# A change to a kernel

A Trainium2 kernel in raw Bass. Each change is traced through the code before it is run; then its result is given, and at the end why.

## The inputs

From the reference program:

~~~python
D_MODEL = 1024
BATCH = 1
SEQ = 1024
DEPTH = 1
N_MIXERS = 3
PLE_DIM = 256
EPS = 1e-6
ATTN_HEADS = 16
ATTN_KV_HEADS = 4
ATTN_HEAD_DIM = 64
WINDOW = 128
ATTN_BLOCK = 128
CONV_WIDTH = 31
SSM_EXPAND = 2
SSM_D_INNER = SSM_EXPAND * D_MODEL
SSM_HEAD_DIM = 64
SSM_HEADS = SSM_D_INNER // SSM_HEAD_DIM
SSM_GROUPS = 8
SSM_STATE = 128
SSM_CONV = 4
SSM_CHUNK = 128
MLP_HIDDEN = 4 * D_MODEL
kernel_name = "hybrid_swa_conformer_ssd_trunk"
~~~

The reference program's inputs, by name, type and shape:

~~~text
x: float32 [1, 1024, 1024]
p: float32 [1, 1, 1024, 256]
mix_norm_g: float32 [1, 1024]
mlp_norm_g: float32 [1, 1024]
ple_norm_g: float32 [1, 1024]
a_wqkv: float32 [1, 1024, 1536]
a_q_norm_g: float32 [1, 64]
a_k_norm_g: float32 [1, 64]
a_sinks: float32 [1, 16]
a_wo: float32 [1, 1024, 1024]
b_w_pw1: float32 [0, 1024, 2048]
b_b_pw1: float32 [0, 2048]
b_w_dw: float32 [0, 31, 1024]
b_b_dw: float32 [0, 1024]
b_ln_g: float32 [0, 1024]
b_ln_b: float32 [0, 1024]
b_w_pw2: float32 [0, 1024, 1024]
b_b_pw2: float32 [0, 1024]
c_w_in: float32 [0, 1024, 6176]
c_w_conv: float32 [0, 4, 4096]
c_b_conv: float32 [0, 4096]
c_dt_bias: float32 [0, 32]
c_A_log: float32 [0, 32]
c_D: float32 [0, 32]
c_norm_g: float32 [0, 2048]
c_w_out: float32 [0, 2048, 1024]
m_w1: float32 [1, 1024, 4096]
m_w2: float32 [1, 4096, 1024]
ple_w_proj: float32 [1, 256, 1024]
ple_w_gate: float32 [1, 1024, 1024]
~~~

## The kernel

This version passes the check below. Parts that the changes do not touch are left out, as marked.

~~~python
from contextlib import ExitStack
import concourse.bass as bass
from concourse import mybir
F32 = mybir.dt.float32
F32R = mybir.dt.float32r
U32 = mybir.dt.uint32
ALU = mybir.AluOpType
ACT = mybir.ActivationFunctionType
AX = mybir.AxisListType
P = 128
BANK = 512
EPS = 1e-6
WARM_UP = 26
HI, LO = 0, 1
PASSES = ((HI, HI), (HI, LO), (LO, HI))
# ... lines 16 to 30 left out
def trunk_layer(nc, x, x_turned, p_turned, head_cols, mlp_g, ple_g, wqkv, sinks, wo, w1, w2, w_proj, w_gate, out):
    T, D = x.shape
    H = sinks.shape[0]
    HD = wo.shape[0] // H
    QKV = wqkv.shape[1]
    KV = (QKV // HD - H) // 2
    G = H // KV
# ... lines 38 to 44 left out
    assert (KT, NB, G, KV, HD, NG, PT, NC) == (8, 8, 4, 4, 64, 8, 2, 2)
# ... lines 46 to 53 left out
    with ExitStack() as ctx:
        def sem(name):
            return ctx.enter_context(nc.semaphore(name))
        def sb(name, shape, dt, where=ctx):
            return where.enter_context(nc.sbuf_tensor(name, shape, dt))
# ... lines 59 to 86 left out
        nmax = sb("nmax", [P, 2, G], F32)
        rmax = sb("rmax", [P, 2, G], F32)
        denom = sb("denom", [P, 2, G], F32)
        rden = sb("rden", [P, 2, G], F32)
# ... lines 91 to 98 left out
        qT = sb("qT", [P, H, P], F32R, in_a)
        kT = sb("kT", [P, 2, KV, 2, P], F32R, in_a)
# ... lines 101 to 105 left out
        probs = sb("probs", [P, 2, G, P + 2], F32, in_a)
# ... lines 107 to 131 left out
        xT_of = ((xT[:, HI], xT[:, LO]), (xT1_hi[:], xT1_lo[:]))
# ... lines 133 to 186 left out
        pair = [ctx.enter_context(nc.psum_tensor(f"pair{i}", [P, 2, BANK], F32)) for i in range(4)]
        ps = [pair[i // 2][:, i % 2, :] for i in range(8)]
# ... lines 189 to 194 left out
        tsum = [WA_f[:, j, LO] for j in range(4)]
# ... lines 196 to 218 left out
        def summed_by(g, i):
            return 4 * (g - 1) + i
        def copied_by(g, name):
            order = ("z11", "z12", "z22") if g == 1 else ("z11", "z22", "z12")
            return 3 * (g - 1) + order.index(name) + 1
        def joined_after(q):
            g, i = group_of(q)
            if g == 1 and i in (1, 3):
                return ("z12", 1) if i == 1 else (None, 0)
            return {3: ("z12", 1), 4: ("z22", 2), 5: ("z11", 3), 6: ("z21", 4)}.get(i, (None, 0))
        raw2 = [wo_raw[:, k, :] for k in RAW2_WB]
        raw2 += [emb[:].rearrange("p b n -> p (b n)")[:, 0:D], emb[:].rearrange("p b n -> p (b n)")[:, D:2 * D],
                 act_buf[:].rearrange("p a n -> p (a n)")]
        R2 = len(raw2)
        def landed(n):
            return 16 * (n // R2 + 1) + (16 if n % R2 < len(RAW2_WB) else 0)
        def row_kept(b):
            return 16 * (3 if b < 2 else 2)
        units = []
        unit_of = {}
        for t in range(STEPS):
            for what in range(2 if PRODUCTS[t // NG][2] is None else 3):
                unit_of[t, what] = len(units)
                units.append((t, what))
        sums_of = [t for t in range(STEPS) if PRODUCTS[t // NG][2] is not None]
        def joined(t):
            return sums_of.index(t) + 1
        def operand(t, which, s):
            k0, n0 = ((0, 1), (0, 0), (1, 1), (1, 0))[t % 4]
            return uT[:, s, 4 * k0 + 2 * which:4 * k0 + 2 * which + 2, n0 * BANK:(n0 + 1) * BANK]
        def unit(t, what):
            return raw2[unit_of[t, what] % R2].rearrange("p (k n) -> p k n", k=2)
        posts = [(j, m, i) for j in range(len(PRODUCTS)) for m in range(4) for i in range(len(PRODUCTS[j][4]))]
        def post_tile(n):
            j, m, i = posts[n]
            r, c, op = PRODUCTS[j][4][i]
            return 4 * r + m, c, op
        def posted_by(b):
            return max(n for n in range(len(posts)) if post_tile(n)[0] == b) + 1
        def posts_until(j):
            return sum(1 for x in posts if x[0] <= j)
        pv_bank = ps[7]
        def proj_bank(X, b, par):
            if X == "q8" and isinstance(b, int) and b == 0:
# ... lines 263 to 269 stand in the diff
        x_in = sem("x_in")
        row_moved = [sem(f"row_moved{i}") for i in range(8)]
        ring_in = [sem(f"ring_in{i}") for i in range(2)]
        emb_in = sem("emb_in")
        out_done = sem("out_done")
        ident_ready = sem("ident_ready")
        half_ready = sem("half_ready")
        zeros_ready = sem("zeros_ready")
        dist_step = sem("dist_step")
        current_ready = sem("current_ready")
        bias_first = sem("bias_first")
        bias_full = sem("bias_full")
        w_hi = sem("w_hi")
        w_split = sem("w_split")
        wb_in = [sem(f"wb_in{k}") for k in range(KT)]
        wo_hi = sem("wo_hi")
        wo_lo = sem("wo_lo")
        x_squared = sem("x_squared")
        x_var = sem("x_var")
        x_rstd = sem("x_rstd")
        x_eps = sem("x_eps")
        columns_in = sem("columns_in")
        gq_ready = sem("gq_ready")
        xt_first = sem("xt_first")
        xt_in = sem("xt_in")
        x_scaled = sem("x_scaled")
        xT_hi = sem("xT_hi")
        xT_ready = sem("xT_ready")
        projected = {X: sem(f"{X}_projected") for X in PARTS}
        squared = {X: sem(f"{X}_squared") for X in PARTS}
        summed = {X: sem(f"{X}_summed") for X in PARTS}
        var_ready = {X: sem(f"{X}_var_ready") for X in PARTS}
        rstd_ready = {X: sem(f"{X}_rstd_ready") for X in PARTS}
        normed = {X: sem(f"{X}_normed") for X in PARTS}
        turned = {X: sem(f"{X}_turned") for X in PARTS}
        T_hi = {X: sem(f"{X}_T_hi") for X in PARTS}
        T_ready = {X: sem(f"{X}_T_ready") for X in PARTS}
        k_shifted = sem("k_shifted")
        v_staged = sem("v_staged")
        v_diffed = sem("v_diffed")
        dv_moved = sem("dv_moved")
        v_hi = sem("v_hi")
        v_ready = sem("v_ready")
        scores_ready = sem("scores_ready")
        wrapped = sem("wrapped")
# ... lines 315 to 379 left out
        def stand(eng, s, value):
            eng.wait_ge(s, value)
            if not isinstance(value, int):
                eng.sem_inc(passed, 1)
        def wait(eng, s, value):
            if not isinstance(value, int) or value > 0:
                eng.wait_ge(s, value)
# ... lines 387 to 402 left out
        def q_rows(odd, s):
            return slice(HD, P) if odd != (s == LO) else slice(0, HD)
        def q_heads(X, odd):
            at = 0 if X == "q0" else H // 2
            return slice(at + odd, at + H // 2, 2)
        def out_bank(b, odd, c):
            return ps[6] if isinstance(b, int) and (b, c) == (1, 0) else ps[2 * odd + c]
        last_pieces = ((7, slice(0, BANK // 2)), (6, slice(BANK // 2, BANK)))
# ... lines 411 to 414 left out
        def b_banks(odd):
            return (ps[6], ps[7]) if odd else (ps[4], ps[5])
# ... lines 417 to 419 left out
        def _(sp):
# ... lines 421 to 579 left out
            for s in range(NB * NC):
                c, b = piece_of(s)
                for i, (_, cols) in enumerate(last_pieces if s == NB * NC - 1 else ((0, slice(0, BANK)),)):
                    sp.wait_ge(out_ready, s + 1 + i)
                    there = slice(c * BANK + cols.start, c * BANK + cols.stop)
# ... lines 585 to 587 left out
        def _(pool):
# ... lines 589 to 594 left out
            def row_norm(squares, var_sem, rstd_sem, b):
                stand(pool, squares, b + 1)
# ... lines 597 to 599 left out
            def x_norm(b):
                stand(pool, x_squared, b + 1)
                pool.tensor_scalar(row_var[:], row_ssq[:], 1.0 / D, EPS, ALU.mult, ALU.add).then_inc(x_var, 1)
                pool.wait_ge(x_var, b + 1)
                pool.tensor_tensor(row_rstd[:], row_var[:], half[:, 0:1], ALU.pow).then_inc(x_rstd, 1)
                pool.tensor_scalar(row_eps[:], row_var[:], EPS, 1.0, ALU.mult, ALU.mult).then_inc(x_eps, 1)
                stand(pool, x_eps, b + 1)
            def scale_x(b):
                pool.wait_ge(xt_in, 16 * b + 16)
                pool.wait_ge(columns_in, 16)
                pool.tensor_tensor(xt[:], xt[:], mix_col.unsqueeze(2).to_broadcast([P, KT, P]),
                                   ALU.mult).then_inc(x_scaled, 1)
            def head_norm(X, b):
                stand(pool, summed[X], b + 1)
                pool.tensor_scalar(var[X][:], ssq[X][:], 1.0 / HD, row_eps[:], ALU.mult, ALU.add).then_inc(var_ready[X], 1)
                pool.wait_ge(var_ready[X], b + 1)
                pool.tensor_tensor(rstd[X][:], var[X][:], half[:, 0:NH[X]], ALU.pow).then_inc(rstd_ready[X], 1)
            pool.memset(kT[:].bitcast(F32), 0.0).then_inc(zeros_ready, 1)
            pool.memset(vprev[:], 0.0).then_inc(zeros_ready, 1)
            pool.memset(current[:], 1.0).then_inc(current_ready, 1)
            pool.wait_ge(current_ready, 1)
            pool.affine_select(out=current[:], in_=current[:], compare_op=ALU.is_ge, fill=0.0,
                               base=0, pattern=[[-1, P]], channel_multiplier=1).then_inc(current_ready, 1)
            pool.iota(dist[:], pattern=[[-1, 2 * P]], base=P, channel_multiplier=1,
                      allow_small_or_imprecise_dtypes=True).then_inc(dist_step, 1)
            pool.wait_ge(dist_step, 1)
            pool.affine_select(out=dist[:], in_=dist[:], compare_op=ALU.is_ge, fill=0.0,
                               base=P, pattern=[[-1, 2 * P]], channel_multiplier=1).then_inc(dist_step, 1)
            pool.wait_ge(dist_step, 2)
            pool.affine_select(out=dist[:], in_=dist[:], compare_op=ALU.is_ge, fill=0.0,
                               base=-1, pattern=[[1, 2 * P]], channel_multiplier=-1).then_inc(dist_step, 1)
            pool.wait_ge(dist_step, 3)
            pool.tensor_tensor(dist[:, 0:P], dist[:, 0:P], dist[:, P:2 * P], ALU.add).then_inc(dist_step, 1)
            pool.wait_ge(dist_step, 4)
            pool.affine_select(out=dist[:, P:2 * P], in_=dist[:, P:2 * P], compare_op=ALU.is_ge, fill=-1e3 * MASKED,
                               base=0, pattern=[[-1, P]], channel_multiplier=1).then_inc(dist_step, 1)
            pool.wait_ge(dist_step, 5)
            def bias_of(h, cols, ready):
                slope = 2.0 ** (-8.0 * (h + 1) / H)
                pool.tensor_scalar(bias[:, h, :], dist[:, cols], -slope, 1.0, ALU.mult, ALU.mult).then_inc(ready, 1)
            for h in range(H):
                if h == 11:
                    scale_x(1)
                    x_norm(0)
                    head_norm("k", 0)
                if h == 14:
                    head_norm("q0", 0)
                bias_of(h, slice(P, 2 * P), bias_first)
# ... lines 648 to 654 stand in the diff
                stand(pool, v_diffed, b + 1)
                if not (isinstance(b, int) and b == 0):
                    stand(pool, pv_done, 4 * b)
                copy(vz[:, 0, HI, :], vprev[:]).then_inc(dv_moved, 1)
            def keep_v(b):
                stand(pool, v_ready, 2 * b + 2)
                copy(vprev[:], vnext[:]).then_inc(dv_moved, 1)
            def mask_probs(t):
                stand(pool, pT_hi, t + 1)
                pool.affine_select(out=pT[:, HI, 0, :], in_=pT[:, HI, 1, :].bitcast(F32), compare_op=ALU.is_gt, fill=0.0,
                                   base=0, pattern=[[0, G], [-1, P]], channel_multiplier=1).then_inc(pT_masked, 1)
                stand(pool, pT_ready, t + 1)
                pool.affine_select(out=pT[:, LO, 0, :], in_=pT[:, LO, 1, :].bitcast(F32), compare_op=ALU.is_gt, fill=0.0,
                                   base=0, pattern=[[0, G], [-1, P]], channel_multiplier=1).then_inc(pT_masked, 1)
            def place_sinks(n, j):
                t, i = 4 * n + j, j % 2
                if not isinstance(t, int) or t >= 2:
                    stand(pool, exps_done, t - 1)
                pool.tensor_scalar(probs[:, i, :, P], sink[:, G * j:G * j + G], 1.0, 1.0, ALU.mult,
                                   ALU.mult).then_inc(sink_placed, 1)
            def body(n, last=False):
                head_norm("q8", n)
                place_sinks(n, 1)
                mask_probs(4 * n - 1)
                if not last:
                    x_norm(n + 1)
                    if not (isinstance(n, int) and n == NB - 2):
                        scale_x(n + 2)
                place_sinks(n, 2)
                dv_hi_part(n)
                mask_probs(4 * n)
                if not last:
                    head_norm("q0", n + 1)
                    keep_v(n)
                place_sinks(n, 3)
                if not last:
                    head_norm("k", n + 1)
                mask_probs(4 * n + 1)
                if not last:
                    shift_k(n + 1)
                    place_sinks(n + 1, 0)
                mask_probs(4 * n + 2)
            pool.wait_ge(consts_in, 16)
            place_sinks(0, 0)
            place_sinks(0, 1)
            head_norm("q8", 0)
            for j in range(GROUPS):
                if j == 3:
                    shift_k(1)
                pool.wait_ge(biased, G * (j + 1))
                for r in range(G):
                    bias_of(G * j + r, slice(0, P), bias_full)
# ... lines 707 to 732 left out
        def _(act):
            def hi_unit(u, kind, k, free=()):
                for s, v in free:
                    wait(act, s, v)
# ... lines 737 to 742 left out
                dst = split_to(kind, k, HI)
                nc.scalar.activation(dst, shaped(raw, dst), ACT.Copy).then_inc(w_hi, 1)
# ... lines 745 to 748 left out
            def x_squares(b):
                act.wait_ge(x_in, 16 * (b + 1))
                wait(act, x_rstd, b)
                nc.scalar.activation(xn[:], xb[:], ACT.Square, accum_out=row_ssq[:]).then_inc(x_squared, 1)
            def xT_hi_part(b, par):
                act.wait_ge(x_scaled, b + 2)
                if not (isinstance(b, int) and b == 1):
                    act.wait_ge(projected["q8"], b - 1)
                nc.scalar.activation(xT_of[par][HI], xt[:], ACT.Copy).then_inc(xT_hi, 1)
            def first_xT_hi(hf):
                act.wait_ge(x_scaled, hf + 1)
                nc.scalar.activation(xT[:, HI, 4 * hf:4 * hf + 4, :], xt[:, 4 * hf:4 * hf + 4, :],
                                     ACT.Copy).then_inc(xT_hi, 1)
            def part_squares(X, b, par):
                act.wait_ge(projected[X], b + 1)
                if isinstance(b, int) and b == 0:
                    if X == "q0":
                        act.wait_ge(turned["k"], 1)
                    if X == "q8":
                        act.wait_ge(summed["q0"], 1)
                elif X == "q0":
                    act.wait_ge(summed["q8"], b)
                elif X == "k":
                    act.wait_ge(summed["q0"], b + 1)
                else:
                    act.wait_ge(turned["k"], b + 1)
                cols = NH[X] * HD
                nc.scalar.activation(kn[:, 0:cols], proj_bank(X, b, par)[:, 0:cols], ACT.Square).then_inc(squared[X], 1)
            def stage_v(b, par):
                act.wait_ge(projected["k"], b + 1)
                wait(act, v_ready, 2 * b)
                wait(act, dv_moved, 2 * b)
                act.wait_ge(x_rstd, b + 1)
                nc.scalar.activation(vnext[:], proj_bank("k", b, par)[:, KV * HD:2 * KV * HD], ACT.Copy,
                                     scale=row_rstd[:]).then_inc(v_staged, 1)
            def v_hi_part(b):
                act.wait_ge(v_staged, b + 1)
                wait(act, pv_done, 4 * b)
                nc.scalar.activation(vz[:, 1, HI, :], vnext[:], ACT.Copy).then_inc(v_hi, 1)
            def k_hi_part(b, par):
                act.wait_ge(turned["k"], b + 1)
                if isinstance(b, int) and b == 0:
                    act.wait_ge(zeros_ready, 1)
                wait(act, k_shifted, b)
                nc.scalar.activation(kT[:, HI, :, 1, :], proj_bank("k", b, par)[:].rearrange("p (a n) -> p a n", a=KV),
# ... lines 794 to 800 stand in the diff
            def exps(n, j):
                t, i = 4 * n + j, j % 2
                act.wait_ge(nmax_ready, t + 1)
                act.wait_ge(sink_placed, t + 1)
                for r in range(G):
                    row = probs[:, i, r, 0:P + 1]
                    ex = nc.scalar.activation(row, row, ACT.Exp, bias=nmax[:, i, r:r + 1],
                                              accum_out=denom[:, i, r:r + 1])
                ex.then_inc(exps_done, 1)
            def pT_hi_part(t, odd):
                act.wait_ge(probs_turned, t + 1)
                wait(act, pv_done, t)
                nc.scalar.activation(pT[:, HI, 1, :], pT_bank[odd][:], ACT.Copy).then_inc(pT_hi, 1)
            def attention_out(n, j):
                t = 4 * n + j
                act.wait_ge(w_split, U_W1)
                act.wait_ge(pv_done, t + 1)
                mine = slice(HD * (j % 2), HD * (j % 2 + 1))
                flat = RES[:].rearrange("p b n -> p (b n)")
                for odd in range(2):
                    moved = nc.scalar.activation(flat[odd * HD:(odd + 1) * HD, bass.ds(n * D + j * 2 * P, 2 * P)],
                                                 pv_bank[mine, odd * 2 * P:(odd + 1) * 2 * P], ACT.Copy)
                moved.then_inc(attended, 1)
            def before(n, j, lag):
                return (n, j - lag) if j >= lag else (n - 1, j - lag + GROUPS)
            def last_part(n, j):
                t = 4 * n + j
                if j == 0:
                    wo_hi_unit(1)
                    exps(n, j)
                    pT_hi_part(t - 1, (j - 1) % 2)
                    attention_out(n - 1, 2)
                    q_hi_part("q8", n, 0)
                    q_hi_part("q8", n, 1)
                    wo_hi_unit(2)
                    wo_hi_unit(3)
                    return
                if j == 2:
                    oT_hi_half(1, 0)
                pT_hi_part(t - 1, (j - 1) % 2)
                attention_out(*before(n, j, 2))
                if j == 1:
                    v_hi_part(n)
# ... lines 844 to 937 left out
            def h_squares(b, summed_sem, base, bb):
                act.wait_ge(attended, NB * GROUPS)
                wait(act, uT_done, 2 * bb)
                stand(act, summed_sem, base + 2 * b + 2)
# ... lines 942 to 950 left out
            def step(b, odd, last=False):
# ... lines 952 to 954 left out
                uT_hi_part(b - 2, b - 2, b_banks(odd))
# ... lines 956 to 994 left out
            def take(q):
# ... lines 996 to 999 left out
                y, z = pair[2 if g % 2 == 1 else 3], pair[0]
# ... lines 1001 to 1095 left out
            def gate(q):
# ... lines 1097 to 1102 left out
                if c in (0, 3):
                    wait(act, out_ready, q - 1)
# ... lines 1105 to 1202 left out
        def _(dve):
            def lo_unit(u, kind, k):
                raw = ring[:, k % 2, :]
                dst, top = split_to(kind, k, LO), split_to(kind, k, HI)
# ... lines 1207 to 1209 left out
                nc.vector.tensor_tensor(dst, shaped(raw, dst), top.bitcast(F32), ALU.subtract).then_inc(w_split, 1)
            def xT_lo_part(b, par):
                dve.wait_ge(xT_hi, b + 2)
                nc.vector.tensor_tensor(xT_of[par][LO], xt[:], xT_of[par][HI].bitcast(F32),
# ... lines 1214 to 1219 left out
            def first_xT_lo(hf):
                dve.wait_ge(xT_hi, hf + 1)
                nc.vector.tensor_tensor(xT[:, LO, 4 * hf:4 * hf + 4, :], xt[:, 4 * hf:4 * hf + 4, :],
# ... lines 1223 to 1229 left out
            def head_scale(X, b, par):
                dve.wait_ge(rstd_ready[X], b + 1)
                if X == "k":
                    dve.wait_ge(v_staged, b + 1)
                cols = NH[X] * HD
                if X != "k":
                    wait(dve, turned[X], b)
                    nc.vector.tensor_tensor(
                        heads[X].rearrange("p (h d) -> p h d", d=HD),
                        proj_bank(X, b, par)[:, 0:cols].rearrange("p (h d) -> p h d", d=HD),
                        rstd[X][:].unsqueeze(2).to_broadcast([P, NH[X], HD]), ALU.mult).then_inc(normed[X], 1)
                    return
                nc.vector.tensor_tensor(
                    heads[X].rearrange("p (h a d) -> p h a d", a=2, d=HD),
                    proj_bank(X, b, par)[:, 0:cols].rearrange("p (h d) -> p h d", d=HD).unsqueeze(2)
                    .to_broadcast([P, NH[X], 2, HD]),
                    rstd[X][:].unsqueeze(2).unsqueeze(3).to_broadcast([P, NH[X], 2, HD]), ALU.mult
                ).then_inc(normed[X], 1)
            def k_lo_part(b, par):
                dve.wait_ge(T_hi["k"], b + 1)
                nc.vector.scalar_tensor_tensor(
                    out=kT[:, LO, :, 1, :], in0=proj_bank("k", b, par)[:].rearrange("p (a n) -> p a n", a=KV),
                    scalar=gk_col, in1=kT[:, HI, :, 1, :].bitcast(F32), op0=ALU.mult,
                    op1=ALU.subtract).then_inc(T_ready["k"], 1)
            def q_lo_part(X, b, odd):
                high, low = q_rows(odd, HI), q_rows(odd, LO)
                dve.wait_ge(T_hi[X], 2 * b + (1 + odd))
                nc.vector.scalar_tensor_tensor(
                    out=qT[low, q_heads(X, odd), :], in0=turn_bank[high, :].rearrange("p (a n) -> p a n", a=G),
                    scalar=gq_s[high, :], in1=qT[high, q_heads(X, odd), :].bitcast(F32), op0=ALU.mult,
                    op1=ALU.subtract).then_inc(T_ready[X], 1)
            def v_diff(b):
                dve.wait_ge(v_staged, b + 1)
                if isinstance(b, int) and b == 0:
                    dve.wait_ge(zeros_ready, 2)
                wait(dve, dv_moved, 2 * b)
                nc.vector.tensor_tensor(vprev[:], vprev[:], vnext[:], ALU.subtract).then_inc(v_diffed, 1)
            def v_lo_part(b):
                dve.wait_ge(v_hi, b + 1)
                nc.vector.tensor_tensor(vz[:, 1, LO, :], vnext[:], vz[:, 1, HI, :].bitcast(F32),
                                        ALU.subtract).then_inc(v_ready, 1)
                dve.wait_ge(dv_moved, 2 * b + 1)
                nc.vector.tensor_tensor(vz[:, 0, LO, :], vprev[:], vz[:, 0, HI, :].bitcast(F32),
                                        ALU.subtract).then_inc(v_ready, 1)
            def add_bias(n, j, first):
                t, i = 4 * n + j, j % 2
# ... lines 1276 to 1285 stand in the diff
                            dve.wait_ge(bias_first, G * (j + 1))
                        else:
                            dve.wait_ge(bias_full, G * (j + 1))
                        wait(dve, probs_turned, t - 1)
# ... lines 1290 to 1296 stand in the diff
                                               in1=nsink[:, G * j:G * j + G], op0=ALU.mult,
                                               op1=ALU.min).then_inc(nmax_ready, 1)
            def invert(n, j):
                t, i = 4 * n + j, j % 2
                dve.wait_ge(exps_done, t + 1)
                nc.vector.reciprocal(rden[:, i, :], denom[:, i, :]).then_inc(rden_ready, 1)
            def scale_probs(n, j):
                t, i = 4 * n + j, j % 2
                dve.wait_ge(rden_ready, t + 1)
                nc.vector.tensor_tensor(probs[:, i, :, 0:P], probs[:, i, :, 0:P],
                                        rden[:, i, :].unsqueeze(2).to_broadcast([P, G, P]),
                                        ALU.mult).then_inc(probs_ready, 1)
            def pT_lo_part(t, odd):
                dve.wait_ge(pT_hi, t + 1)
                nc.vector.tensor_tensor(pT[:, LO, 1, :], pT_bank[odd][:], pT[:, HI, 1, :].bitcast(F32),
                                        ALU.subtract).then_inc(pT_ready, 1)
            def last_part(n, j):
                t = 4 * n + j
                if j == 0:
                    add_bias(n, j, False)
                    wo_lo_unit(1)
                    head_scale("q8", n, 1)
                    pT_lo_part(t - 1, (j - 1) % 2)
                    v_diff(n)
                if j == 1:
                    q_lo_part("q8", n, 0)
                    q_lo_part("q8", n, 1)
                    add_bias(n, j, False)
                    pT_lo_part(t - 1, (j - 1) % 2)
                    v_lo_part(n)
                    wo_lo_unit(2)
                    wo_lo_unit(3)
                if j == 2:
                    add_bias(n, j, False)
                    oT_lo_half(1, 0)
                    pT_lo_part(t - 1, (j - 1) % 2)
                    wo_lo_unit(4)
                if j == 3:
                    add_bias(n, j, False)
                    pT_lo_part(t - 1, (j - 1) % 2)
                    wo_lo_unit(5)
                invert(n, j)
                scale_probs(n, j)
                if j == 3:
# ... lines 1341 to 1386 left out
            def wo_lo_unit(k):
                dve.wait_ge(wo_hi, k + 1)
                nc.vector.tensor_tensor(wo_s[:, LO, k, :], wo_raw[:, k, :], wo_s[:, HI, k, :].bitcast(F32),
                                        ALU.subtract).then_inc(wo_lo, 1)
            def oT_lo_half(b, hf):
                dve.wait_ge(oT_hi, 2 * b + (hf + 1))
                nc.vector.tensor_tensor(oT[:, hf, LO, :], flat[:, bass.ds(b * D + hf * BANK, BANK)],
# ... lines 1394 to 1431 left out
            def add_attention(b, odd):
# ... lines 1433 to 1435 left out
                for c in range(NC):
                    nc.vector.tensor_tensor(flat[:, bass.ds(b * D + c * BANK, BANK)], out_bank(b, odd, c)[:],
# ... lines 1438 to 1443 left out
            def uT_lo_part(b, bb, banks):
                for hf in range(2):
                    dve.wait_ge(uT_hi, 2 * bb + (hf + 1))
                    nc.vector.tensor_tensor(uT[:, LO, 4 * hf:4 * hf + 4, bass.ds(b * P, P)],
# ... lines 1448 to 1450 left out
            def step(b, odd, last=False):
# ... lines 1452 to 1454 left out
                add_attention(b, odd)
                uT_lo_part(b - 2, b - 2, b_banks(odd))
# ... lines 1457 to 1480 left out
            def t1_second():
                dve.wait_ge(t_step, 1)
                nc.vector.tensor_tensor(tsum[T1], tsum[T1], u(LO, 0, 1), ALU.add).then_inc(t_step, 1)
            def t1_third():
                dve.wait_ge(t_step, 2)
                nc.vector.tensor_tensor(tsum[T1], tsum[T1], u(LO, 0, 0), ALU.subtract).then_inc(t_sum, 1)
# ... lines 1487 to 1489 left out
            def t2_second():
                dve.wait_ge(t_step, 3)
                nc.vector.tensor_tensor(tsum[T2], tsum[T2], u(LO, 1, 1), ALU.add).then_inc(t_sum, 1)
# ... lines 1493 to 1495 left out
            def t3_second():
                dve.wait_ge(t_step, 5)
                nc.vector.tensor_tensor(tsum[T3], tsum[T3], u(LO, 0, 0), ALU.subtract).then_inc(t_sum, 1)
# ... lines 1499 to 1501 left out
            def t4_second():
                dve.wait_ge(t_step, 5)
                nc.vector.tensor_tensor(tsum[T4], tsum[T4], u(LO, 1, 0), ALU.add).then_inc(t_sum, 1)
            def t_lo_part(j):
                dve.wait_ge(t_hi, j + 1)
                nc.vector.tensor_tensor(t_s[:, j, LO], tsum[j], t_s[:, j, HI].bitcast(F32),
                                        ALU.subtract).then_inc(t_ready, 1)
            def a_sum_part(g, i):
                if i not in (1, 2, 3, 4):
                    return
                dst = a_source(g, i)
                if i == 1:
                    dve.wait_ge(w1_in[g % 2], 32 * ((g + 1) // 2))
                    add = nc.vector.tensor_tensor(dst, w1_quadrant(g, 0, 1), w1_quadrant(g, 1, 1), ALU.add)
                if i == 2:
                    dve.wait_ge(a_sum, summed_by(g, 1))
                    add = nc.vector.tensor_tensor(dst, a_source(g, 1), w1_quadrant(g, 0, 0), ALU.subtract)
                if i == 3:
                    dve.wait_ge(a_sum, summed_by(g, 2))
                    add = nc.vector.tensor_tensor(dst, w1_quadrant(g, 1, 0), a_source(g, 2), ALU.subtract)
                if i == 4:
                    if g == 1:
                        dve.wait_ge(z_ready, 8)
                    add = nc.vector.tensor_tensor(dst, w1_quadrant(g, 0, 0), w1_quadrant(g, 0, 1), ALU.subtract)
# ... lines 1526 to 1534 left out
            def a_lo_part(q):
                g, i = group_of(q)
                dve.wait_ge(a_hi, q + 1)
                nc.vector.tensor_tensor(a_slot[q % 4][:, LO], a_source(g, i), a_slot[q % 4][:, HI].bitcast(F32),
                                        ALU.subtract).then_inc(a_ready, 1)
            def join_chains(q):
# ... lines 1541 to 1545 left out
                y, z, x = pair[2 if g % 2 == 1 else 3], pair[0], pair[1]
# ... lines 1547 to 1553 left out
                if g == 1 and name == "z12":
                    nc.vector.tensor_tensor(buf, pair[3][:], buf, ALU.add).then_inc(z12_part, 1)
# ... lines 1556 to 1591 left out
            def op_lo_part(t):
                for which in range(2):
                    dve.wait_ge(op_hi, 2 * t + which + 1)
                    nc.vector.tensor_tensor(operand(t, which, LO), unit(t, which), operand(t, which, HI).bitcast(F32),
# ... lines 1596 to 1664 left out
            def post(n):
# ... lines 1666 to 1672 left out
                cols = slice(c * BANK, (c + 1) * BANK)
                bank = ps[4 * (posts[n][0] % 2) + posts[n][1]]
                nc.vector.tensor_tensor(RES[:, b, cols], RES[:, b, cols], bank[:], op).then_inc(posted, 1)
            def uT_lo_part_d(i):
                for hf in range(2):
                    dve.wait_ge(uT_hi, 2 * (NB + i) + (hf + 1))
                    there = u_late[:, :, 4 * hf:4 * hf + 4, i * P:(i + 1) * P]
                    nc.vector.tensor_tensor(there[:, LO], d_banks(i)[hf][:].rearrange("p (k n) -> p k n", k=4),
# ... lines 1681 to 1715 left out
            def add_gated(s):
                c, b = piece_of(s)
                cols = slice(c * BANK, (c + 1) * BANK)
                dve.wait_ge(sig_ready, s + 1)
                if s == NB * NC - 1:
                    for i, (at, half_cols) in enumerate(last_pieces):
# ... lines 1722 to 1725 left out
                        res_cols = slice(c * BANK + half_cols.start, c * BANK + half_cols.stop)
# ... lines 1727 to 1740 left out
            def form(name):
# ... lines 1742 to 1757 left out
                x, y, op = {"T1": lambda: (b12, b11, ALU.subtract), "T2": lambda: (b22, gate_raw["T1"], ALU.subtract),
# ... lines 1759 to 1761 left out
                            "S3": lambda: (there, part("A11", LO), ALU.add),
                            "S2": lambda: (gate_raw["A22"], gate_raw["S3"], ALU.subtract),
                            "S4_first": lambda: (part("A12", HI), there, ALU.subtract),
                            "S4": lambda: (there, part("A12", LO), ALU.add)}[name]()
                nc.vector.tensor_tensor(there, x, y, op).then_inc(gate_sum, 1)
            def gate_lo_part(name):
# ... lines 1768 to 1770 left out
                nc.vector.tensor_tensor(gate_operand(name, LO), gate_raw[name], gate_operand(name, HI).bitcast(F32),
# ... lines 1772 to 1781 left out
            def eT_lo_part(k):
                dve.wait_ge(eT_hi, k + 1)
                nc.vector.tensor_tensor(eT[:, LO, k, :], emb_row(k), eT[:, HI, k, :].bitcast(F32),
# ... lines 1785 to 1835 left out
        def _(pe):
            def project_first(X, *parts):
                w, at = {"k": (wq_kv, 0), "q0": (wq_q, 0), "q8": (wq_q, BANK)}[X]
                for m, unit_k in parts:
# ... lines 1840 to 1842 left out
                    if m == HI:
                        pe.wait_ge(w_hi, u + 1)
                    else:
                        pe.wait_ge(w_split, u + 1)
                    for kt in (2 * unit_k, 2 * unit_k + 1):
                        for s in (HI, LO) if m == HI else (HI,):
                            mm = nc.tensor.matmul(proj_bank(X, 0, 0)[:], xT[:, s, kt, :], w[:, m, kt, at:at + BANK],
                                                  start=(m == HI and kt == 0 and s == HI), stop=(m == LO and kt == KT - 1))
                if parts[-1] == (LO, KT // 2 - 1):
                    mm.then_inc(projected[X], 1)
            def project(X, b, par, kts=range(KT)):
                if kts[0] == 0:
                    pe.wait_ge(xT_ready, b + 2)
                    if X == "q0":
                        pe.wait_ge(T_ready["k"], b)
                    if X == "k":
                        pe.wait_ge(normed["q8"], b)
                    if X == "q8":
                        pe.wait_ge(normed["q0"], b + 1)
                w, at = {"k": (wq_kv, 0), "q0": (wq_q, 0), "q8": (wq_q, BANK)}[X]
                for kt in kts:
                    for i, (s, m) in enumerate(PASSES):
                        mm = nc.tensor.matmul(proj_bank(X, b, par)[:], xT_of[par][s][:, kt, :], w[:, m, kt, at:at + BANK],
                                              start=(kt == 0 and i == 0), stop=(kt == KT - 1 and i == 2))
                if kts[-1] == KT - 1:
                    mm.then_inc(projected[X], 1)
            def turn_k(b, par):
                pe.wait_ge(normed["k"], b + 1)
                for v in range(KV):
                    mm = nc.tensor.transpose(proj_bank("k", b, par)[:, v * P:(v + 1) * P], kn[:, v * P:(v + 1) * P], ident[:])
                mm.then_inc(turned["k"], 1)
            def turn_q(X, b):
                pe.wait_ge(normed[X], b + 1)
                if X == "q8":
                    pe.wait_ge(T_ready["q0"], 2 * b + 2)
                else:
                    wait(pe, T_ready["q8"], 2 * b)
                for a in range(4):
                    mm = nc.tensor.transpose(turn_bank[:, a * P:(a + 1) * P],
                                             heads[X][:, a * P:(a + 1) * P], ident[:])
                mm.then_inc(turned[X], 1)
            def scores(n, j):
                t = 4 * n + j
# ... lines 1886 to 1898 stand in the diff
                wait(pe, pT_ready, t - 1)
                for r in range(G):
                    mm = nc.tensor.transpose(pT_bank[j % 2][:, pos(r) * P:(pos(r) + 1) * P],
                                             probs[:, j % 2, r, 0:P], ident[:])
                mm.then_inc(probs_turned, 1)
            def weigh_values(n, j):
                t = 4 * n + j
                pe.wait_ge(pT_ready, t + 1)
                pe.wait_ge(v_ready, 2 * n + 1)
                wait(pe, attended, t)
                done = 0
                for kt in (1, 0):
                    if kt == 0:
                        pe.wait_ge(pT_masked, 2 * t + 2)
                        pe.wait_ge(v_ready, 2 * n + 2)
                    for s, m in PASSES:
                        at = 2 * HD * (j // 2)
                        mm = nc.tensor.matmul(pv_bank[:], vz[:, kt, s, at:at + 2 * HD], pT[:, m, kt, :],
                                              start=(done == 0), stop=(done == 5))
                        done += 1
                mm.then_inc(pv_done, 1)
            def before(n, j, lag):
                return (n, j - lag) if j >= lag else (n - 1, j - lag + GROUPS)
            def body(n, par, first=False, last=False):
                for j in range(GROUPS):
                    scores(n, j)
                    if j == 0 and last:
                        project_out(0, False, ks=range(0, 1), cs=range(0, 1))
                    if j == 0 and not last:
                        if first:
                            project_first("q8", (HI, 3), (LO, 2), (LO, 3))
                        else:
                            project("q8", n, par, kts=Q8_TAIL)
                        project("q0", n + 1, 1 - par, kts=range(0, 4))
                    if j == 1:
                        if not last:
                            project("q0", n + 1, 1 - par, kts=range(4, KT))
                        turn_q("q8", n)
                        if not last:
                            project("k", n + 1, 1 - par, kts=range(0, 2))
                    if j == 2 and not last:
                        project("k", n + 1, 1 - par, kts=range(2, KT))
                    if j == 3 and not last:
# ... lines 1942 to 1958 left out
            def project_out(b, odd, ks=range(KT), cs=range(NC)):
# ... lines 1960 to 1968 left out
                wait(pe, h_added, 2 * b - 2)
                for k in ks:
# ... lines 1971 to 1975 left out
                    for c in cs:
                        for i, (s, m) in enumerate(PASSES):
                            mm = nc.tensor.matmul(out_bank(b, odd, c)[:], oT[:, hf, s, k % 4 * P:(k % 4 + 1) * P],
                                                  wo_s[:, m, k, c * BANK:(c + 1) * BANK],
                                                  start=(k == 0 and i == 0), stop=(k == KT - 1 and i == 2))
                    if k % 4 == 3 and NC - 1 in cs:
                        mm.then_inc(wo_half, 1)
# ... lines 1983 to 1987 left out
            project_first("k", (HI, 0), (HI, 1), (LO, 0), (HI, 2), (LO, 1), (HI, 3), (LO, 2), (LO, 3))
            project_first("q0", (HI, 0), (HI, 1), (LO, 0), (LO, 1), (HI, 2), (HI, 3), (LO, 2), (LO, 3))
            turn_k(0, 0)
            project_first("q8", (HI, 0), (HI, 1), (LO, 0), (HI, 2), (LO, 1))
# ... lines 1992 to 2005 left out
            def turn_h(b, bb, banks):
# ... lines 2007 to 2010 left out
                wait(pe, uT_ready, 2 * bb - 2)
                for hf in range(2):
                    for k in range(4):
                        kt = 4 * hf + k
                        mm = nc.tensor.transpose(banks[hf][:, k * P:(k + 1) * P], hn[:, kt * P:(kt + 1) * P], ident[:])
                    mm.then_inc(uT_done, 1)
            def step(b, odd):
                project_out(b, odd)
                turn_h(b - 2, b - 2, b_banks(odd))
# ... lines 2020 to 2024 left out
            for i in range(2 * MT):
# ... lines 2026 to 2034 left out
                wait(pe, z_squared, i - 3)
                for kt in range(KT):
                    for q, (s, r) in enumerate(PASSES):
                        mm = nc.tensor.matmul(ps[i % 4][:], w1_s[:, s, kt, m * P:(m + 1) * P],
                                              uT[:, r, kt, th * BANK:(th + 1) * BANK],
                                              start=(kt == 0 and q == 0), stop=(kt == KT - 1 and q == 2))
                mm.then_inc(z_ready, 1)
# ... lines 2042 to 2049 left out
            def product(q):
# ... lines 2051 to 2054 left out
                if i == 0:
# ... lines 2056 to 2059 left out
                    wait(pe, zq_ready, 4 * (g - 2))
                if i in (1, 5) and g == 1:
                    pe.wait_ge(z_squared, 8)
                if i == 1:
                    wait(pe, z_added, 3 * (g - 2) + (2 if g == 2 else 1))
                if i in (2, 4) or (i == 3 and g > 1):
                    pe.wait_ge(z_copied, copied_by(g, {2: "z11", 3: "z22", 4: "z12"}[i]))
                if i == 5:
                    wait(pe, z_added, 3 * (g - 2) + 3)
                if i == 6:
                    pe.wait_ge(z_added, 3 * (g - 1) + 2)
                chain = {1: pair[0], 3: pair[3] if g == 1 else pair[0], 5: pair[1]}.get(i, pair[2 if g % 2 == 1 else 3])
                opens, closes = i in (0, 1, 5) or (g == 1 and i == 3), i in (3, 5, 6) or (g == 1 and i == 1)
                for m in range(2):
                    for k in range(4):
                        for n, (s, r) in enumerate(PASSES):
                            mm = nc.tensor.matmul(chain[:, m, :], a_slot[q % 4][:, s, k, m * P:(m + 1) * P],
                                                  right(i)(r)[:, k, :], start=(opens and k == 0 and n == 0),
                                                  stop=(closes and k == 3 and n == 2), skip_group_check=True)
                mm.then_inc(prod_done, 1)
            for q in range(NP):
                product(q)
            def contract(t):
# ... lines 2083 to 2089 left out
                for m in range(4):
                    for k in range(2):
                        for n, (s, r) in enumerate(PASSES):
                            mm = nc.tensor.matmul(ps[4 * (j % 2) + m][:], operand(t, 0, s)[:, k, m * P:(m + 1) * P],
                                                  operand(t, 1, r)[:, k, :], start=(g == 0 and k == 0 and n == 0),
                                                  stop=(g == NG - 1 and k == 1 and n == 2), skip_group_check=True)
                mm.then_inc(step_done, 1)
            def turn_d(i):
# ... lines 2098 to 2107 left out
                for hf in range(2):
                    for k in range(4):
                        kt = 4 * hf + k
                        mm = nc.tensor.transpose(d_banks(i)[hf][:, k * P:(k + 1) * P], hn[:, kt * P:(kt + 1) * P], ident[:])
                    mm.then_inc(uT_done, 1)
# ... lines 2113 to 2116 left out
            def gate(name, m, ks=range(4)):
# ... lines 2118 to 2129 left out
                for k in ks:
                    for q, (u, r) in enumerate(PASSES):
                        mm = nc.tensor.matmul(ps[at][:], gate_operand(left, u)[:, k, m * P:(m + 1) * P],
# ... lines 2133 to 2135 left out
                if ks[-1] == 3:
                    mm.then_inc(gate_done, 1)
            def embed(s):
# ... lines 2139 to 2152 left out
                for at, cols in last_pieces if s == NB * NC - 1 else ((ps.index(embed_bank(s)), slice(0, BANK)),):
                    if s == NB * NC - 1 and at != 7:
                        pe.wait_ge(gated, s)
                    for k in range(PT):
                        for q, (u, m) in enumerate(PASSES):
                            mm = nc.tensor.matmul(ps[at][:, cols], eT[:, u, k, b * P:(b + 1) * P],
                                                  wp_s[:, m, k, c * BANK + cols.start:c * BANK + cols.stop],
                                                  start=(k == 0 and q == 0), stop=(k == PT - 1 and q == 2))
                    mm.then_inc(proj_done, 1)
# ... lines 2162 to 2216 left out
~~~

## The check

Each version is built for the chip and then run in the instruction-level simulator with its race detector on. The run must end, and the outputs must be finite and agree with the reference within bounds. A version can fail by a data race, a semaphore race, a deadlock, NaN or inf, wrong values, a read of memory that it has not written, or a refusal by the build. The simulator fills memory that was never written with NaN and refuses most reads of bytes that still belong to an earlier tile.

## Change 1, to the kernel above

~~~diff
--- before.py
+++ after.py
@@ -263,7 +263,7 @@
                 return ps[7]
             return ps[1 - par] if X == "k" else ps[par]
         score_bank = (ps[2], ps[3])
-        score_keys = [bank.rearrange("p (h a n) -> p h a n", h=2, a=2) for bank in score_bank]
+        score_keys = pair[1][:].rearrange("p b (h a n) -> p b h a n", h=2, a=2)
         pT_bank = (ps[4], ps[5])
         consts_in = sem("consts_in")
         gain_in = sem("gain_in")
@@ -648,7 +648,7 @@
             def copy(to, what):
                 return pool.tensor_scalar(to, what.bitcast(F32), 1.0, 1.0, ALU.mult, ALU.mult)
             def shift_k(b):
-                stand(pool, scores_ready, 8 * b)
+                stand(pool, scores_ready, 16 * b)
                 copy(kT[:, :, :, 0, :].rearrange("p s v n -> p (s v) n"),
                      kT[:, :, :, 1, :].rearrange("p s v n -> p (s v) n")).then_inc(k_shifted, 1)
             def dv_hi_part(b):
@@ -794,7 +794,7 @@
                                      ACT.Copy, scale=gk_col).then_inc(T_hi["k"], 1)
             def q_hi_part(X, b, odd):
                 act.wait_ge(turned[X], b + 1)
-                wait(act, scores_ready, 8 * b + (-4 if X == "q0" else 0))
+                wait(act, scores_ready, 16 * b + (-8 if X == "q0" else 0))
                 rows = q_rows(odd, HI)
                 nc.scalar.activation(qT[rows, q_heads(X, odd), :], turn_bank[rows, :].rearrange("p (a n) -> p a n", a=G),
                                      ACT.Copy, scale=gq_s[rows, :]).then_inc(T_hi[X], 1)
@@ -1276,10 +1276,10 @@
                 if first:
                     dve.wait_ge(current_ready, 2)
                 for half_bank in range(2):
-                    stand(dve, scores_ready, 2 * t + (1 + half_bank))
-                    nc.vector.copy_predicated(score_keys[half_bank][:, :, 0, :],
+                    stand(dve, scores_ready, 4 * t + (2 + 2 * half_bank))
+                    nc.vector.copy_predicated(score_keys[:, :, half_bank, 0, :],
                                               current[:].bitcast(U32).unsqueeze(1).to_broadcast([P, 2, P]),
-                                              score_keys[half_bank][:, :, 1, :]).then_inc(wrapped, 1)
+                                              score_keys[:, :, half_bank, 1, :]).then_inc(wrapped, 1)
                 for r in range(G):
                     if r == 0:
                         if first:
@@ -1290,7 +1290,7 @@
                     if r % 2 == 0:
                         stand(dve, wrapped, 2 * t + (1 + r // 2))
                     nc.vector.tensor_tensor_reduce(
-                        probs[:, i, r, 0:P], score_keys[r // 2][:, r % 2, 0, :],
+                        probs[:, i, r, 0:P], score_keys[:, r % 2, r // 2, 0, :],
                         bias[:, G * j + r, :], 1.0, 0.0, ALU.add, ALU.max, rmax[:, i, r:r + 1]).then_inc(biased, 1)
                 dve.wait_ge(biased, 4 * t + 4)
                 nc.vector.scalar_tensor_tensor(out=nmax[:, i, :], in0=rmax[:, i, :], scalar=-1.0,
@@ -1886,13 +1886,15 @@
                 pe.wait_ge(T_ready["q0" if j < 2 else "q8"], 2 * n + 2)
                 pe.wait_ge(T_ready["k"], n + 1)
                 wait(pe, biased, 4 * t)
-                for r in range(G):
-                    dst = score_bank[r // 2][:, (r % 2) * 2 * P:(r % 2 + 1) * 2 * P]
+                for h in range(G // 2):
                     for m in (HI, LO):
-                        mm = nc.tensor.matmul(dst, qT[:, G * j + r, :], kT[:, m, j, :, :].rearrange("p a n -> p (a n)"),
-                                              start=(m == HI), stop=(m == LO))
-                    if r % 2 == 1:
-                        mm.then_inc(scores_ready, 1)
+                        for odd in range(2):
+                            rows = slice(0, P) if m == HI else q_rows(odd, HI)
+                            mm = nc.tensor.matmul(score_bank[odd][:, h * 2 * P:(h + 1) * 2 * P], qT[rows, G * j + 2 * h + odd, :],
+                                                  kT[rows, m, j, :, :].rearrange("p a n -> p (a n)"),
+                                                  start=(m == HI), stop=(m == LO))
+                            if m == LO:
+                                mm.then_inc(scores_ready, 1)
             def turn_probs(n, j):
                 t = 4 * n + j
                 pe.wait_ge(probs_ready, t + 1)
~~~

### Trace

1. The hunks in order.
 - Line 266: `score_keys` changes from a list of two per-bank views to one view of `pair[1]`, [P, 2 banks, h=2, a=2, 128].
 - `shift_k`: the wait on `scores_ready` goes from 8b to 16b.
 - `q_hi_part`: the wait goes from 8b (less 4 for q0) to 16b (less 8).
 - `add_bias`, wrap loop: waits become 4t+2 and 4t+4, and each `copy_predicated` takes `score_keys[:, :, half_bank, ...]`.
 - `add_bias`, reduce loop: the input becomes `score_keys[:, r % 2, r // 2, 0, :]`.
 - `scores`: the loop is h, then m, then odd. The bank is `score_bank[odd]`, the columns are h*256 to h*256+256, the LO pass uses 64 rows, and each LO matmul increments `scores_ready`.

2. Index mapping of `score_keys`. `ps = [pair[i // 2][:, i % 2, :] ...]` makes ps[2] and ps[3] the two banks of `pair[1]`. Head r = 2h+odd is written to bank odd, columns h*256 onward. The reduce for r reads bank r%2, half r//2, first 128 columns. For r=1 the write goes to ps[3] columns 0:256 and the read takes ps[3] columns 0:128. For r=2 both are ps[2] from column 256. Bias row G*j+r still belongs to head r. The mapping agrees.

3. Does the narrowed LO pass lose a needed term? `q_rows(odd, HI)` gives rows 0:64 for even heads and 64:128 for odd ones; the LO part of q lies in the other half. G*j+2h is even, so the head's parity is odd's value, as in `q_heads`. `head_scale` writes k twice (a=2), so kT holds the same 64 values in both row halves. The HI pass over 128 rows gives (q_hi+q_lo)·k_hi, and the LO pass over 64 rows gives q_hi·k_lo. Only q_lo·k_lo goes, the term that `PASSES` also leaves out. The stationary and moving operands start at the same partition, 0 or 64. Values stay sound.

4. Do accumulation groups clear each other? The PSUM page of the Trainium skill says a starting matmul clears the written-bits of the whole 2 KiB bank on its quadrants. Order for h=0: HI to ps[2] (start), HI to ps[3] (start), LO to ps[2] (stop), LO to ps[3] (stop). Then h=1 starts on ps[2]. Each bank has one open group at a time, and h=0's sums are complete when h=1 clears bits; data is kept. The two 64-row LO matmuls of one h are in different row tiles but go to different banks. This suspicion closes.

5. Counts of `scores_ready`. Each (n, j) gives 4 increments, so a block gives 16. At t=0: after h=0 the value is 2, after h=1 it is 4. At t=5: 22 and 24, the waits being 4·5+2=22 and 4·5+4=24. At t=31: 126 and 128. `shift_k(b)` needs all of blocks before b: 16b. `q_hi_part("q0", b)` needs j=0,1 of block b-1: 16(b-1)+8 = 16b-8. `q8` needs the whole of block b-1: 16b. `place_sinks` and `exps` use other semaphores. Any further waiter in left-out lines cannot be checked. All increments come from TensorE, whose matmuls complete in program order. The printed counts close.

6. Operand legality of the wrap. `score_keys[:, :, half_bank, 0, :]` is [P, 2, 128], with a step of one bank (512 fp32) between the two; the mask broadcast is [P, 2, P], the same shape. One VectorE access spans two banks, as `pair[3][:]` does in `join_chains`. Elements are fp32, partitions come from dim 0. Nothing is refused here.

7. Which banks are in use while the first wrap runs? The question follows from the column swap: before, heads 0 and 1 filled ps[2] and heads 2 and 3 filled ps[3], so the wrap after the first half touched only ps[2] while TensorE wrote ps[3]. Now take t=0.
 - TensorE for h=0: four matmuls into ps[2] and ps[3], columns 0:256. `scores_ready` reaches 2.
 - TensorE for h=1: next in the queue are `score_bank[0][:, 256:512]` with m=HI and `score_bank[1][:, 256:512]`, then the two LO matmuls. Between the h trips the loop has no wait.
 - VectorE: `stand(dve, scores_ready, 4 * t + (2 + 2 * half_bank))` with half_bank 0 waits for 2, then `copy_predicated` reads and writes ps[2] columns 0:256 and ps[3] columns 0:256 on all 128 partitions.
 So VectorE is in both banks and all four quadrants while TensorE may write columns 256:512 of those banks.

8. Does anything order them? The only wait on TensorE before the h loop that concerns these banks is `wait(pe, biased, 4 * t)`, which covers the preceding group's reduces, not this group's wrap. `wrapped` is waited on by VectorE alone in the printed lines, and nothing could stand inside the fully printed h loop anyway. The VectorE wait for 4t+2 orders the wrap after h=0, not after h=1, which would need 4t+4. The accesses are therefore unordered.

9. Do disjoint columns save it? The PSUM page of the Trainium skill states that two different engines on the same bank and quadrant at once raise a collision, at disjoint columns as well, with wrong reads and dropped writes; the rule is to guard by bank × quadrant. Thus bytes being disjoint does not close it. The pair is exposed at later t too: at t=5 the wait for 22 releases the wrap while increments 23 and 24 are outstanding, and at t=31 the wait for 126 does the same. When VectorE is already standing at the wait, h=1's four 256-column matmuls are just starting, so real overlap is likely as well as permitted.

10. The remaining accesses. The second wrap waits for 4t+4, so all four groups are finished. The reduces follow both wraps in the VectorE stream and wait on `wrapped`, so they too come after 4t+4. The next `scores` waits for `biased` 4(t+1), which comes after both wraps and all four reduces. Only the first wrap against h=1 remains open. No new wait points backward: TensorE does not wait for the wrap within a group, so no cycle arises.

11. Weighing. Values, groups, counts and shapes hold. The first wrap of a group shares ps[2] and ps[3] with unordered TensorE writes, already at t=0. The forecast is a race reported as a PSUM bank conflict in the first attention group; the remaining doubt is whether the detector judges by bank or by bytes.

Verdict before the run: it fails with a data race (chance of passing: 12 in 100).

### Result

The version failed with a data race.

~~~text
PsumBankConflict: PSUM bank conflict (core 0): DVE READ(pair1) and the earlier PE WRITE(pair1) both use PSUM bank 2, partitions 0-31, and nothing orders them: the earlier instruction is PE instruction #103 and engine DVE is only synchronized with PE instructions through #102.
Prior Instruction I-5317 :  PE Matmult out=[dt.float32@pair1_set+256:[[1024, 128], [1, 256]]] in=[dt.float32r@kT_set:[[2048, 128], [1, 256]], dt.float32r@qT_set+256:[[2048, 128], [1, 128]]] start_tensor_calc=True stop_tensor_calc=False tile_size=(128, 128) tile_position=(0, 0) 
Current Instruction I-2944 : DVE CopyPredicated wait:S[scores_ready]>=2 out=[dt.float32@pair1_set:[[1024, 128], [512, 2], [1, 128]]] in=[dt.uint32@current_set:[[128, 128], [0, 2], [1, 128]], dt.float32@pair1_set+128:[[1024, 128], [512, 2], [1, 128]]]  update:S[wrapped]++1
~~~

## Trying a fix

Steps 7 to 9 found this fault. DVE's `copy_predicated`, released by `scores_ready` at 2, knows TensorE only through #102. Matmul #103 writes `pair1` from column 256 (h=1, HI) in PSUM bank 2. The first wrap must also await the second half's matmuls.

~~~diff
--- before.py
+++ after.py
@@ -1277,5 +1277,5 @@
                     dve.wait_ge(current_ready, 2)
                 for half_bank in range(2):
-                    stand(dve, scores_ready, 4 * t + (2 + 2 * half_bank))
+                    stand(dve, scores_ready, 4 * t + 4)
                     nc.vector.copy_predicated(score_keys[:, :, half_bank, 0, :],
                                               current[:].bitcast(U32).unsqueeze(1).to_broadcast([P, 2, P]),
~~~

Both wraps now follow all four LO matmuls, so neither shares `ps[2]` or `ps[3]` with a running write of its group; `biased` holds back the next group. The number of `stand` calls, and so `passed`, is unchanged, and TensorE never waits for a wrap inside a group, so no cycle appears. Remaining risks are an unadjusted count in a left-out line and the check's view of 64-row matmuls following 128-row ones in a bank. A pass is likely. Chance of passing: 85 in 100.

The patched version passed the check.

The run confirms that waiting for `4 * t + 4` before both wraps removes the conflict in the simulator; the patched version was not run on a chip. The patch cures the fault and keeps the 64-row LO pass, the bank layout and the four increments per group. It gives up the overlap of the first wrap with the h=1 matmuls, which this layout cannot allow. The second wait is now redundant, and the printed code shows no other place to mend.

## Why change 1 failed

The deciding rule is in the PSUM page of the Trainium skill: two engines sharing a bank and quadrant must be ordered, whatever the columns. Before the change, each `copy_predicated` took one bank, whose two heads were finished when its wait passed. On a chip, colliding reads mostly return wrong data and colliding VectorE writes are mostly dropped, so harm is possible when the accesses overlap in time; not run.

The trace in hindsight. The forecast was right. Steps 7 to 9 decided it: the first wrap's release value, its reach into both banks, and the missing wait between the h trips. Step 5 set aside unseen waiters on `scores_ready`; the finding does not rest on them, and the patched version passes with the same four increments per group. The doubt in step 11 is settled: the reported accesses lie in disjoint columns, and the checker objected by bank and partitions. The patched version keeps the same banks, the 64-row LO pass and the column order, so in the simulator those places gave no fault. No second fault was named.

To carry over. When a change interleaves matmul outputs across PSUM banks, recheck which banks are still to be written when each partial semaphore count releases a VectorE or ScalarE access; finished columns do not free a bank that TensorE still writes in the same 32-partition quadrant.
